# A change to a kernel

A Trainium2 kernel in raw Bass. Each change is traced through the code before it is run; then its result is given, and at the end why.

## The inputs

From the reference program:

~~~python
D_MODEL = 2048
BATCH = 1
SEQ = 256
DEPTH = 1
DEC_BATCH = 8
DEC_SEQ = 1
PAST_LEN = 2048
PAGE_SIZE = 128
D_MIX = D_MODEL
W_LRU = D_MIX // 2
W_SSD = D_MIX - W_LRU
LRU_HEADS = 16
LRU_BLOCK = W_LRU // LRU_HEADS
LRU_C = 8.0
SSD_HEAD_DIM = 64
SSD_HEADS = W_SSD // SSD_HEAD_DIM
SSD_GROUPS = 2
SSD_HPG = SSD_HEADS // SSD_GROUPS
SSD_STATE = 128
SSD_CHUNK = 128
CONV_W = 4
SSD_CONV_DIM = W_SSD + 2 * SSD_GROUPS * SSD_STATE
IN_COLS = 2 * W_LRU + W_SSD + SSD_CONV_DIM + SSD_HEADS
D_FF = 5632
N_MOD = 9
EPS = 1e-6
kernel_name = "hymba_style_rglru_ssd_macaron_decoder_step"
~~~

The reference program's inputs, by name, type and shape:

~~~text
x_prompt: float32 [1, 256, 2048]
x_sample: float32 [8, 1, 2048]
c_prompt: float32 [1, 2048]
c_sample: float32 [8, 2048]
state_lru_h: float32 [1, 8, 1024]
state_lru_conv: float32 [1, 8, 3, 1024]
state_ssm: float32 [1, 8, 16, 64, 128]
state_ssd_conv: float32 [1, 8, 3, 1536]
w_ada: float32 [1, 2048, 18432]
b_ada: float32 [1, 18432]
g_ffn1: float32 [1, 2048]
w_up1: float32 [1, 2048, 11264]
w_down1: float32 [1, 5632, 2048]
g_mix: float32 [1, 2048]
w_in: float32 [1, 2048, 4624]
lru_conv_w: float32 [1, 4, 1024]
lru_conv_b: float32 [1, 1024]
lru_wa: float32 [1, 16, 64, 64]
lru_ba: float32 [1, 1024]
lru_wi: float32 [1, 16, 64, 64]
lru_bi: float32 [1, 1024]
lru_lambda: float32 [1, 1024]
ssd_conv_w: float32 [1, 4, 1536]
ssd_conv_b: float32 [1, 1536]
ssd_dt_bias: float32 [1, 16]
ssd_A_log: float32 [1, 16]
ssd_D: float32 [1, 16]
ssd_norm_g: float32 [1, 1024]
w_out: float32 [1, 2048, 2048]
g_ffn2: float32 [1, 2048]
w_up2: float32 [1, 2048, 11264]
w_down2: float32 [1, 5632, 2048]
w_ada_f: float32 [2048, 4096]
b_ada_f: float32 [4096]
g_final: float32 [2048]
~~~

## The kernel

This version passes the check below. Parts that the changes do not touch are left out, as marked.

~~~python
from contextlib import ExitStack
import concourse.bass as bass
from concourse import mybir
F32 = mybir.dt.float32
F32R = mybir.dt.float32r
ALU = mybir.AluOpType
ACT = mybir.ActivationFunctionType
AX_X = mybir.AxisListType.X
P = 128
D = 2048
KD = D // P
NT = 256
NB = 8
COLS = NT + NB
FF = 5632
KF = FF // P
NCHUNK = 2
KC = KF // NCHUNK
# ... lines 19 to 24 stand in the diff
NHEAD = 16
NSTATE = 128
CW = 4
CONV_C = W + 2 * 2 * NSTATE
KX = CONV_C // P
IN_COLS = 2 * W + W + CONV_C + NHEAD
EPS = 1e-6
PAIR = 256
PIECE = 4 * PAIR
# ... lines 34 to 36 left out
SH1, SC1, G1, SH2, SC2, G2, SH3, SC3, G3, SHF, SCF = range(11)
# ... lines 38 to 47 left out
PIECES = {
# ... lines 49 to 64 left out
    at, copies, row = {}, [], 0
    for name, n in blocks:
        at[name] = row
        done = 0
# ... lines 69 to 76 left out
C_TILES = -(-(9 * KD) // P)
E_TILES = 4
# ... lines 79 to 86 left out
OUT_AT, OUT_COPIES, OUT_TILES, OUT_ROWS = packed(OUT_BLOCKS)
class Chain:
    def __init__(self, eng, sem):
        self.eng, self.sem, self.n = eng, sem, 0
# ... lines 91 to 94 left out
    def wait(self, n=None):
        self.eng.wait_ge(self.sem, self.n if n is None else n)
    def link(self, ins):
        self.add(ins)
        self.wait()
def build(nc, ins, outs):
    with ExitStack() as ctx:
        def sb(name, shape, dt=F32):
            return ctx.enter_context(nc.sbuf_tensor(name, shape, dt))
        def sem(name):
            return ctx.enter_context(nc.semaphore(name))
        x = sb("x", [P, KD, COLS])
        h_hi = sb("h_hi", [P, KD, COLS], F32R)
        h_lo = sb("h_lo", [P, KD, COLS], F32R)
        raw = sb("raw", [P, 4, 2 * PIECE])
        w_hi = sb("w_hi", [P, 4, PIECE], F32R)
        w_lo = sb("w_lo", [P, 4, PIECE], F32R)
        small = sb("small", [P, ROW_TILES * P])
        mods = sb("mods", [P, 11, KD, 9])
        gain = sb("gain", [P, KD, 9])
        ident = sb("ident", [P, P])
        tri = sb("tri", [P, P])
        ones = sb("ones", [P, P])
        cT = sb("cT", [P, KD, 32])
        eps = sb("eps", [P, 1])
        rstd = sb("rstd", [P, COLS])
        sumsq = sb("sumsq", [P, 2, COLS])
        part = sb("part", [P, 2, COLS])
        part2 = sb("part2", [P, 2, COLS])
        samp = sb("samp", [P, KD, NB])
        silu_g = sb("silu_g", [P, 2, COLS])
        ntile = sb("ntile", [P, 4, NT])
# ... lines 127 to 132 left out
        def layout(entries):
            at, made = base, []
            for name, shape, dt in entries:
                made.append(nc.alloc_sbuf_tensor_at(name, shape, dt, offset=at))
                size = 4
                for n in shape[1:]:
                    size *= n
                at += -(-size // 32) * 32
            assert at <= base + room, (entries[0][0], at - base, room)
            return made
        ada, act_hi, act_lo = layout([
# ... lines 144 to 156 stand in the diff
         gates_w, th, rec, dA, spt, sp2, sp3, sp4, lam2, half_b, exp_a, cst, decl, tot, cdf, dfeat,
         dts_f, dcs_f, xsdt, zs, later, ident_r, ncs) = layout([
# ... lines 159 to 183 left out
        main = ctx.enter_context(nc.psum_tensor("main", [P, 4, 512], F32))
        b4, b5, b6, b7 = (ctx.enter_context(nc.psum_tensor(f"b{n}", [P, 512], F32))
# ... lines 186 to 192 stand in the diff
        drained = [sem("drained_even"), sem("drained_odd")]
        ada_used, ada_copied = sem("ada_used"), sem("ada_copied")
        ada_turned, mod_ready = sem("ada_turned"), sem("mod_ready")
# ... lines 196 to 202 stand in the diff
        aff_ready, hhi_ready, h_ready = sem("aff_ready"), sem("hhi_ready"), sem("h_ready")
        act_chain, dve_chain, pool_chain = sem("act_chain"), sem("dve_chain"), sem("pool_chain")
# ... lines 205 to 231 left out
        w_ada = ins["w_ada"][0].rearrange("(k p) n -> p k n", p=P)
# ... lines 233 to 240 left out
        def smallcol(name, n, at=0):
            return small[:, ROW_AT[name] + at:ROW_AT[name] + at + n]
        g_of = {n: smallcol(n, KD) for n in ("g_ffn1", "g_mix", "g_ffn2", "g_final")}
        plan = []
# ... lines 245 to 251 stand in the diff
                plan.append(("down", s, DNS // 2, 2, e, o, (f, c)))
                s, e, o = s + DNS, e + DNS // 2, o + DNS // 2
# ... lines 254 to 259 left out
        for what, n, at in (("xbc", KX // 4 - 1, S_DT + 1), ("lru", S_Z - S_LRU, S_LRU),
                            ("z", S_OUT - S_Z, S_Z), ("out", S_FF2 - S_OUT, S_OUT)):
# ... lines 262 to 269 left out
        for at, every, groups in ((UPS + 1, 2, 2), (UPS + DNS - 3, 1, UPS + 3), (2 * UPS + DNS, 2, 3),
                                  (S_FF2 + 2, 2, 3), (S_FF2 + UPS, 2, 4), (S_FF2 + UPS + DNS, 2, 4)):
# ... lines 272 to 284 left out
        for a in range(3 * KD, 11 * KD):
            if step_of[a] in GAP_STEPS:
                at = step_of[a] - (2 if a % 4 < 2 else 1)
            else:
                at = max(step_of[a - 4] + 1, step_of[a] - 1)
            loads_at.setdefault(at, []).append(a)
        def stream(n):
            q, i = divmod(n, UPS)
# ... lines 293 to 303 stand in the diff
        E_DT = [g[4] for g in plan if g[0] == "dt"][0]
        XBC_AT = [(g[1], g[4], g[5]) for g in plan if g[0] == "xbc"]
# ... lines 306 to 312 stand in the diff
        PIECE_KIND = {"up": "full", "down": "down", "dt": "dt", "xbc": "full", "lru": "full",
                      "z": "full", "out": "full"}
# ... lines 315 to 317 left out
        def at_step(seg, i, k):
            kind, s0_, _, per, e0, o0, _ = seg
# ... lines 320 to 349 left out
        def quarter_unit(u):
            q, pair = divmod(u, UPS)
            return [w_up[0][:, 4 * q:4 * q + 4, at + pair * PAIR:at + (pair + 1) * PAIR] for at in (0, FF)]
# ... lines 353 to 359 stand in the diff
            return raw[:, m // 2, first * wide:(first + n) * wide]
        def split_view(t, m, kind):
# ... lines 362 to 377 left out
        def row_copies(eng, copies, landed):
            for name, r, tile, at, m in copies:
                dst = rowbuf[at:at + m, tile, :] if tile < E_TILES else latebuf[at:at + m, tile - E_TILES, :]
                eng.dma_start(dst, rows_of(name)[r:r + m, :]).then_inc(landed, 16)
        def y_bank(n):
            return b4[:, :] if n % 5 == 2 else main[:, (0, 1, None, 2, 3)[n % 5], :]
# ... lines 384 to 390 stand in the diff
                if v > 3:
                    yield (v // 8, v % 8, "full") if v < 2 * UNITS else (UPS, v - 2 * UNITS, "down")
        block = ctx.enter_context(nc.Block())
        @block.sync
        def _(sp):
            def ada_load(a):
                vec, k = divmod(a, KD)
                sp.wait_ge(ada_used, a - 3)
                if vec >= SHF:
                    src = w_ada_f[:, k, (vec - SHF) * D:(vec - SHF + 1) * D]
                else:
# ... lines 402 to 425 stand in the diff
                if u % 4 == 2:
                    for a in loads_at.get(u // 4, ()):
                        ada_load(a)
            for n, seg in enumerate(plan):
                kind, s_first, _, per, _, _, what = seg
                for i, _ in turns(seg):
                    for k in range(per):
                        s = at_step(seg, i, k)[0]
                        for j in range(4):
                            sp.wait_ge(lo_done, s * 8 + (2 * j - 6))
# ... lines 436 to 536 left out
        def _(act):
            ch = Chain(act, act_chain)
# ... lines 539 to 545 stand in the diff
            def pieces_ahead(s, j, kind, nxt):
                for m in (2 * j + 3, 2 * j + 4):
# ... lines 548 to 551 left out
                    elif nxt is not None:
                        hi_piece(s + 1, m - 8, nxt)
# ... lines 554 to 572 stand in the diff
            def norm_hi(shift, a0, s, inserts):
                for k in range(KD):
                    act.wait_ge(aff_ready, a0 + (2 + k if k else 1))
                    A(h_hi[:, k, 0:NT], ntile[:, k % 4, :], ACT.Identity,
                      bias=mods[:, shift, k, 0:1]).then_inc(hhi_ready, 1)
                    if k == 0:
                        act.wait_ge(aff_ready, a0 + 2)
                        A(h_hi[:, :, NT:COLS], samp[:, :, :], ACT.Copy).then_inc(hhi_ready, 1)
                    if k in inserts:
                        hi_piece(s, inserts[k], "full")
# ... lines 583 to 601 stand in the diff
                act.wait_ge(piece_used, 8 * step + (8 if par else 4))
                if idx < 2:
# ... lines 604 to 608 left out
                A(windows(r)[:, :, :, CW - 1], main[:, 2 * par:2 * par + 2, NT:COLS], ACT.Copy).then_inc(drained[par], 1)
                act.wait_ge(drained[par], before + 1)
# ... lines 611 to 656 left out
            def act_tasks(kind, t, j):
# ... lines 658 to 750 left out
                if kind == "out":
                    if u == 2:
                        act.wait_ge(out_turned, 2)
                        A(outrow[:, 0:4, :], b5[:, :].rearrange("p (a n) -> p a n", n=P), ACT.Copy)
                        A(outrow[:, 4, :], b6[:, 0:P], ACT.Copy).then_inc(out_rows_ready, 1)
                        act.wait_ge(out_rows_ready, 1)
                        for name, r, tile, at, m in OUT_COPIES:
                            dst = outs[name].rearrange({3: "a b c -> (a b c)", 4: "a b c d -> (a b c d)"}[
                                len(outs[name].shape)]).rearrange("(r p) -> r p", p=P)
                            act.dma_start(dst[r:r + m, :], outrow[at:at + m, tile, :]).then_inc(stored, 16)
                        act.wait_ge(prep_done, 3)
                        act.dma_start(outs["ssm_prompt"][0, 0].rearrange("(t q) p n -> (q p) t n", q=2),
                                      s0[:, :, :]).then_inc(stored, 16)
                if kind == "out" and u == 15:
# ... lines 765 to 771 stand in the diff
                    hi_piece(s, m, kind)
                if pair == 8 and q < QS - 1:
# ... lines 774 to 776 left out
                if q == 0:
                    act.wait_ge(piece_used, 2 * u + 1)
                    A(acc_g[:, two, :], main[:, 0:2, 0:COLS], ACT.Copy).then_inc(drained[0], 1)
# ... lines 780 to 794 stand in the diff
                kind, s_first, count, per, _, _, what = seg
                nxt = last_kind(n)
                for i, last in turns(seg):
                    for k in range(per):
                        s, e_, o_, par = at_step(seg, i, k)
                        follows = nxt if last and k == per - 1 else PIECE_KIND[kind]
                        for j in range(4):
                            if s == S_OUT - 1 and j == 3:
                                for t in range(KW):
                                    if t % 4 == 0:
                                        act.wait_ge(piece_used, 8 * S_OUT - 3 + t // 4)
# ... lines 806 to 828 left out
        def _(dve):
            ch = Chain(dve, dve_chain)
            TT, TS, STT = dve.tensor_tensor, dve.tensor_scalar, dve.scalar_tensor_tensor
            def lo_piece(s, m, kind):
                v = s * 8 + m
                dve.wait_ge(hi_done, v + 1)
                TT(split_view(w_lo, m, kind), raw_piece(m, kind),
                   split_view(w_hi, m, kind).bitcast(F32), ALU.subtract).then_inc(lo_done, 1)
# ... lines 837 to 846 left out
            def mod_place(vec):
# ... lines 848 to 854 left out
                ins_.then_inc(mod_ready, 1)
            def quarter_place(q):
                dve.wait_ge(ada_turned, q + 1)
                src = b4[:, 0:PAIR].rearrange("p (c v h r) -> p c v h r", c=2, v=2, h=2)
                for v in range(2):
                    for c in range(2):
                        k = slice(4 * q + c, 4 * q + c + 3, 2)
# ... lines 862 to 899 stand in the diff
                            g_of[name].unsqueeze(2).to_broadcast([P, KD, 9]), ALU.add, ALU.mult))
            def make_gate(vec, factor):
                dve.wait_ge(mod_ready, vec + 3)
# ... lines 903 to 958 left out
            def place(b):
# ... lines 960 to 965 left out
                elif b < 2 + KD // 2:
                    k = 2 * (b - 2)
                    ins_ = dve.tensor_copy(x[:, k:k + 2, 0:NT], bank[:, :].rearrange("p (k n) -> p k n", k=2))
                elif b == 2 + KD // 2:
                    ins_ = dve.tensor_copy(small[:, E_TILES * P:(E_TILES + 4) * P], bank[:, :])
                else:
# ... lines 972 to 1004 stand in the diff
                elif idx > 6:
                    dve.wait_ge(ix_ready, idx - 6)
                    dve.wait_ge(gate_made, 2 * (idx - 6))
            def conv_tile(idx, j, marks, w):
                tap, _ = conv_params(idx, j)
# ... lines 1010 to 1079 left out
            def dve_tasks(kind, t, j, s, o_, e_):
# ... lines 1081 to 1202 left out
                if kind == "z" and u == 7:
# ... lines 1204 to 1225 left out
                    dve.wait_ge(mod_ready, G2 + 3)
                    ch.link(dve.memset(sumsq[:, :, :], 0.0))
                if kind == "out" and j in ((1, 3) if t else (2, 3)):
                    par = j // 2 if t else j - 2
                    done = 8 * s + (8 if par else 4 if t else 6)
                    add_branch(G2, done, par, (e_, o_)[par], 2 * (2 * t + par), True, u == 15)
                if kind == "out" and u == 13:
                    make_gain(SC3, "g_ffn2")
# ... lines 1234 to 1240 stand in the diff
                for s, m, kind in pieces[:-1]:
                    lo_piece(s, m, kind)
                if q:
                    dve.wait_ge(piece_used, 2 * u + 1)
                    TT(acc_g[:, two, :], acc_g[:, two, :], main[:, 0:2, 0:COLS], ALU.add).then_inc(drained[0], 1)
                for s, m, kind in pieces[-1:]:
                    lo_piece(s, m, kind)
                if pair == 9 and q < QS - 1:
                    quarter_place(q + 1)
# ... lines 1250 to 1256 stand in the diff
                    mod_place(G1)
                if q:
# ... lines 1259 to 1265 stand in the diff
                    TT(act_lo[:, two, :], part[:, :, :], act_hi[:, two, :].bitcast(F32),
                       ALU.subtract).then_inc(act_ready, 1)
            for n, seg in enumerate(plan):
                kind, s_first, count, per, _, _, what = seg
# ... lines 1270 to 1331 left out
        def _(pe):
            MM = nc.tensor.matmul
            def turn(out, src):
                return nc.tensor.transpose(out, src, ident[:, :])
            def column_to_rows(out, col, stop=True):
                return MM(out, col.to_broadcast([P, P]), ident[:, :], is_transpose=True, start=True, stop=stop)
            def turn_part(out, src, rows=P):
                return MM(out, src, ident[0:rows, 0:rows], start=True, stop=True)
            def ada_product(a):
# ... lines 1341 to 1347 left out
                last.then_inc(ada_used, 1)
            def quarter_product(q, i, slot):
                if i == 0:
                    pe.wait_ge(*((mod_ready, q) if q else (c_ready, 1)))
                for kk in range(2):
                    for j in range(4):
                        last = MM(b4[32 * j:32 * j + 32, 0:PAIR], cT[:, 2 * i + kk, :],
# ... lines 1355 to 1360 stand in the diff
                if q is not None:
                    quarter_product(q, i, n % 4)
                    return
                for j in range(4):
                    last = MM(b7[32 * j:32 * j + 32, :], cT[:, i, :], ada[:, n % 4, j * 512:(j + 1) * 512],
                              start=i == 0, stop=i == KD - 1, tile_position=(0, 32 * j))
                last.then_inc(ada_used, 1)
            def ada_turn(vec):
                pe.wait_ge(ada_copied, vec + 3)
# ... lines 1370 to 1373 left out
            def quarter_turn(q):
                pe.wait_ge(ada_copied, q + 1)
                for c in range(2):
                    last = turn(b4[:, c * P:(c + 1) * P], ada_sum[:, c * P:(c + 1) * P])
                last.then_inc(ada_turned, 1)
            def sumsq_total(n):
                pe.wait_ge(sumsq_ready, n)
                MM(b6[:, 0:COLS], ones[:, :], sumsq[:, 0, :], start=True, stop=False)
                MM(b6[:, 0:COLS], ones[:, :], sumsq[:, 1, :], start=False, stop=True).then_inc(sumsq_spread, 1)
# ... lines 1383 to 1414 left out
            def rows_batch(b):
                bank = (b5, b6)[b % 2]
                if b >= 2:
                    pe.wait_ge(rows_placed, b - 1)
                if b == 0:
                    pe.wait_ge(consts_ready, 1)
                    pe.wait_ge(c_rows, C_ROWS)
                    for tile in range(C_TILES):
                        last = turn(bank[:, tile * P:(tile + 1) * P], rowbuf[:, tile, :])
                elif b == 1:
                    pe.wait_ge(early_rows, EARLY_ROWS)
                    for tile in range(C_TILES, E_TILES):
                        last = turn(bank[:, (tile - C_TILES) * P:(tile - C_TILES + 1) * P], rowbuf[:, tile, :])
                elif b < 2 + KD // 2:
                    pe.wait_ge(x_rows, 32)
                    k = 2 * (b - 2)
                    for kk in range(2):
                        for c in range(2):
                            last = turn(bank[:, kk * NT + c * P:kk * NT + (c + 1) * P],
                                        xrows[:, c, (k + kk) * P:(k + kk + 1) * P])
                else:
                    pe.wait_ge(late_rows, LATE_ROWS)
                    pe.wait_ge(std_ready, 1)
                    at = E_TILES + 4 * (b - 2 - KD // 2)
                    for n, tile in enumerate(range(at, min(at + 4, ROW_TILES))):
                        rows = min(P, ROWS - tile * P)
                        last = (turn if rows == P else turn_part)(
                            bank[:, n * P:n * P + rows], latebuf[0:rows, tile - E_TILES, :], *([rows] if rows < P else []))
                    if b == 3 + KD // 2:
# ... lines 1444 to 1466 stand in the diff
                        pe.wait_ge(h_ready, k + 1)
                    for half in range(2):
                        cols = slice(kk * PAIR + half * P, kk * PAIR + half * P + P)
                        out = main[:, 2 * g + half, 0:COLS]
                        wh, wl = w_hi[:, m, cols], w_lo[:, m, cols]
# ... lines 1472 to 1474 left out
                last.then_inc(piece_used, 1)
# ... lines 1476 to 1559 left out
            def pe_tasks(kind, t, j, e_):
# ... lines 1561 to 1602 left out
                if kind == "out" and u == 1:
                    pe.wait_ge(captured, 10)
                    pe.wait_ge(h_captured, 4)
                    for tile in range(OUT_TILES):
                        bank = (b5, b6)[tile // 4]
                        if tile == 4:
                            pe.wait_ge(std_ready, 3)
                        last = turn(bank[:, (tile % 4) * P:(tile % 4 + 1) * P], outcol[:, tile * P:(tile + 1) * P])
                        if tile == 3 or tile == OUT_TILES - 1:
                            last.then_inc(out_turned, 1)
# ... lines 1613 to 1619 stand in the diff
                if pair == 8 and q < QS - 1:
                    quarter_turn(q + 1)
# ... lines 1622 to 1707 left out
def kernel(**inputs):
# ... lines 1709 to 1713 left out
    arrays, ins, outs = {}, {}, {}
# ... lines 1715 to 1717 left out
        ins[name] = nc.dram_tensor(f"in_{name}", a.shape, _mybir.dt.from_np(a.dtype), kind="ExternalInput").ap()
    for name, shape in _OUTS:
        outs[name] = nc.dram_tensor(f"out_{name}", shape, _mybir.dt.float32, kind="ExternalOutput").ap()
# ... lines 1721 to 1723 left out
~~~

## The check

Each version is built for the chip and then run in the instruction-level simulator with its race detector on. The run must end, and the outputs must be finite and agree with the reference within bounds. A version can fail by a data race, a semaphore race, a deadlock, NaN or inf, wrong values, a read of memory that it has not written, or a refusal by the build. The simulator fills memory that was never written with NaN and refuses most reads of bytes that still belong to an earlier tile. The race detector takes semaphore waits and drains, with what follows from them, as order. Queue order serves between TensorE's matmuls and transposes, except in the row-tile case below; on another engine it does not order a compute instruction's write after an earlier compute instruction's read, whatever the distance. It also counts as data races, when nothing orders them, two engines on one PSUM bank and 32-partition quadrant, reads included; two matmuls from different row tiles of one tiling mode into one bank and quadrant; and two Pool instructions in which different Q7 cores both read or both write the same 16 partitions, the cores being counted from each operand's start partition. A wait on an engine's compute instruction covers its earlier compute instructions. Most reads of SBUF or PSUM bytes last written under another tensor's name are refused, padding included.

## Change 1, to the kernel above

~~~diff
--- before.py
+++ after.py
@@ -19,6 +19,7 @@
 UPS = KC // 2
 QS = KD // 4
 UNITS = QS * UPS
+NA = 6
 DNS = KD // 2
 W = 1024
 KW = W // P
@@ -144,13 +145,14 @@
             ("ada", [P, 4, D], F32), ("act_hi", [P, KC, COLS], F32R), ("act_lo", [P, KC, COLS], F32R)])
         ada_sum = outcol[:, 0:512]
         gap_sum = silu_g.rearrange("p a n -> p (a n)")[:, 0:512]
-        _, first, rowbuf = layout([
-            ("ada_s", [P, 4, D], F32), ("first", [P, 4, D], F32), ("rowbuf", [P, E_TILES, P], F32)])
+        _, rowbuf = layout([("ada_s", [P, 4, D], F32), ("rowbuf", [P, E_TILES, P], F32)])
         xrows = raw[:, 2:4, :]
         latebuf = mods[:, 5:11, :, :].rearrange("p a k r -> p (a k r)")[
             :, 0:(ROW_TILES - E_TILES) * P].rearrange("p (t n) -> p t n", n=P)
         _, acc_g, acc_u = layout([
             ("ada_a", [P, 4, D], F32), ("acc_g", [P, KC, COLS], F32), ("acc_u", [P, KC, COLS], F32)])
+        token_sums = part2[:, 0, 0:4].rearrange("p (a c) -> p a c", c=2)
+        squares_out = acc_u.rearrange("p a n -> p (a n)")[:, 0:2 * D].rearrange("p (c n) -> p c n", c=2)
         shift_row, yrows, ysrow = layout([
             ("shift_row", [P, D], F32), ("yrows", [P, 2, D], F32), ("ysrow", [P, P], F32)])
         (xbc, out_l, cin, cfull, cval, xdt, xdec, btok, cbm, s0, s0t, state, spread_b, spread_c,
@@ -186,7 +188,11 @@
                           for n in range(4, 8))
         w_landed = [sem(f"w_landed{j}") for j in range(4)]
         ada_landed = [sem(f"ada_landed{j}") for j in range(4)]
-        first_landed = [sem(f"first_landed{j}") for j in range(4)]
+        first_copied, first_turned, first_placed = sem("first_copied"), sem("first_turned"), sem("first_placed")
+        token_squared = sem("token_squared")
+        token_std, token_rstd, token_spread, row_rstd = (
+            sem(n) for n in ("token_std", "token_rstd", "token_spread", "row_rstd"))
+        gate_half = sem("gate_half")
         u_landed = [sem(f"u_landed{j}") for j in range(4)]
         hi_done, lo_done = sem("hi_done"), sem("lo_done")
         piece_used = sem("piece_used")
@@ -196,7 +202,6 @@
         act_ready = sem("act_ready")
         consts_ready = sem("consts_ready")
         c_rows, x_rows, early_rows, late_rows = (sem(n) for n in ("c_rows", "x_rows", "early_rows", "late_rows"))
-        xs_placed, square_made, square_added = sem("xs_placed"), sem("square_made"), sem("square_added")
         silu_made = sem("silu_made")
         rows_turned, rows_placed, c_ready = sem("rows_turned"), sem("rows_placed"), sem("c_ready")
         sumsq_ready, sumsq_spread, std_ready = sem("sumsq_ready"), sem("sumsq_spread"), sem("std_ready")
@@ -245,7 +250,7 @@
         def ffn_plan(f, s, e, o):
             for c in range(NCHUNK):
                 if (f, c) == (0, 0):
-                    s, e, o = s + UPS, e + UNITS, o + UNITS
+                    s, e, o = s + UPS, e + UNITS + NA, o + UNITS + NA
                 else:
                     plan.append(("up", s, UPS, 1, e, o, (f, c)))
                     s, e, o = s + UPS, e + UPS, o + UPS
@@ -293,11 +298,17 @@
             if q == QS - 1:
                 return None, 3 * (QS - 1) + i
             return (q + 1, i) if i < 8 else (None, 3 * q + i - 8)
-        group_at = {UPS * q + i: range(UPS * q + i - 1, UPS * q + i + 1) for q in range(QS) for i in (1, 3, 5, 7)}
+        group_at = {UPS * q + i: range(UPS * q + i - 1, UPS * q + i + 1) for q in range(1, QS) for i in (1, 3, 5, 7)}
         group_at.update({UPS * q + 10: range(UPS * q + 8, UPS * q + 11) for q in range(QS - 1)})
-        group_at.update({38: range(37, 39), 40: range(39, 40)})
-        assert [n for u in sorted(group_at) for n in group_at[u]] == list(range(40))
-        slot_landed, stream_landed = [32] * 4, []
+        group_at.update({6: range(4, 6), 7: range(6, 8), 38: range(37, 39), 40: range(39, 40)})
+        group_after_part = {8: range(0, 2), 11: range(2, 4)}
+        groups = [group_after_part[w] for w in sorted(group_after_part)] + [group_at[u] for u in sorted(group_at)]
+        assert [n for g in groups for n in g] == list(range(40))
+        stream_loads = {}
+        for n in range(40):
+            at = n + 4 if n < 4 or n >= 8 else (7, 8, 8, 9)[n - 4]
+            stream_loads.setdefault(at, []).append(n)
+        slot_landed, stream_landed = [64] * 4, []
         for n in range(40):
             slot_landed[n % 4] += 16 if stream(n)[0] is None else 32
             stream_landed.append(slot_landed[n % 4])
@@ -306,7 +317,7 @@
         Z_AT = [(g[1], g[4], g[5]) for g in plan if g[0] == "z"]
         XL_AT = [(g[1], g[4]) for g in plan if g[0] == "lru"]
         DRAIN_GL = [g[5] for g in plan if g[0] == "lru"][0]
-        N1 = QS * 5
+        N1 = QS * 5 + 1
         N2 = N1 + KD + 1
         S_LAST = S_END - DNS
         GROUPS = [(g, c) for g in range(4) for c in range(2)]
@@ -353,7 +364,18 @@
         def quarter_columns(q, i, v):
             return w_ada[:, 2 * i:2 * i + 2, v * D + q * 512:v * D + (q + 1) * 512]
         def quarter_slot(i):
-            return (ada, first)[i // 4][:, i % 4, :].rearrange("p (v k n) -> p v k n", k=2, v=2)
+            return ada[:, i, :].rearrange("p (v k n) -> p v k n", k=2, v=2)
+        w_up_parts = ins["w_up1"][0].rearrange("(k p) (g n) -> p k g n", p=P, g=2)
+        def landings(s, m):
+            own = m if s < UPS else m - m % 2
+            return 16 * (s + 1) + 16 * len([t for t in range(s + 1) if 8 * t + own < 2 * NA])
+        def part_source(w):
+            e, u = divmod(w, NA)
+            return w_up_parts[:, 2 * e:2 * e + 2, :, u * PAIR:(u + 1) * PAIR]
+        def eighth_columns(e, i, v):
+            return w_ada[:, 4 * i:4 * i + 4, v * D + e * 256:v * D + (e + 1) * 256]
+        def eighth_slot(i):
+            return ada[:, i, :].rearrange("p (v k n) -> p v k n", k=4, v=2)
         def raw_piece(m, kind):
             n, wide = PIECES[kind][m], WIDE[kind]
             first = PIECES[kind][m - 1] if m % 2 else 0
@@ -384,7 +406,6 @@
         def item_place(n):
             q, i = n // 4, n % 4
             return 4 * (q // 2) + i, slice(4 * (q % 2), 4 * (q % 2) + 4)
-        FIRST_PIECES = {3: (1, 2, 3)}
         LATE_COPIES = [c for c in ROW_COPIES if c[2] >= E_TILES]
         def unit_pieces(u):
             for v in (2 * u + 3, 2 * u + 4):
@@ -402,24 +423,43 @@
                     src = w_ada[:, k, vec * D:(vec + 1) * D]
                 sp.dma_start(ada[:, k % 4, :], src).then_inc(ada_landed[k % 4], 16)
             row_copies(sp, [c for c in ROW_COPIES if c[2] < C_TILES], c_rows)
-            for i in range(8):
+            def eighth_load(e, i):
+                if e:
+                    sp.wait_ge(ada_used, i + 1)
                 for v in range(2):
-                    sp.dma_start(quarter_slot(i)[:, v], quarter_columns(0, i, v)).then_inc(
-                        (ada_landed, first_landed)[i // 4][i % 4], 16)
-            for u in range(UNITS):
-                if u == 2:
+                    sp.dma_start(eighth_slot(i)[:, v], eighth_columns(e, i, v)).then_inc(ada_landed[i], 16)
+            def part_load(w):
+                if w >= 8:
+                    sp.wait_ge(lo_done, w - 7)
+                dst = raw[:, w // 2 % 4, (w % 2) * PIECE:(w % 2 + 1) * PIECE].rearrange(
+                    "p (k g n) -> p k g n", k=2, g=2)
+                for g in range(2):
+                    sp.dma_start(dst[:, :, g, :], part_source(w)[:, :, g, :]).then_inc(
+                        (w_landed, u_landed)[w % 2][w // 2 % 4], 16)
+            for i in range(4):
+                eighth_load(0, i)
+            part_load(0)
+            part_load(1)
+            for i in range(4):
+                eighth_load(1, i)
+                if i == 2:
                     sp.wait_ge(rows_turned, 2 + KD // 2)
-                n = u - 4
-                if 0 <= n < 40:
-                    sp.wait_ge(ada_used, n + (5 if n >= 4 else 1))
+                    sp.wait_ge(token_std, 1)
+                part_load(2 + i)
+            for u in range(NA // 2, UNITS):
+                for n in stream_loads.get(u, ()):
+                    sp.wait_ge(ada_used, n + 5)
                     q, i = stream(n)
                     if q is None:
                         sp.dma_start(ada[:, n % 4, :], w_ada[:, i, G1 * D:(G1 + 1) * D]).then_inc(ada_landed[n % 4], 16)
                     else:
                         for v in range(2):
                             sp.dma_start(quarter_slot(n % 4)[:, v], quarter_columns(q, i, v)).then_inc(ada_landed[n % 4], 16)
-                if u >= 4:
-                    sp.wait_ge(lo_done, 2 * u - 6)
+                if u < NA:
+                    part_load(2 * u)
+                    part_load(2 * u + 1)
+                    continue
+                sp.wait_ge(lo_done, 2 * u - 6)
                 for g, src in enumerate(quarter_unit(u)):
                     dst = raw[:, u % 4, g * PIECE:(g + 1) * PIECE].rearrange("p (k n) -> p k n", k=4)
                     sp.dma_start(dst, src).then_inc((w_landed, u_landed)[g][u % 4], 16)
@@ -539,7 +579,7 @@
             A = nc.scalar.activation
             def hi_piece(s, m, kind):
                 v = s * 8 + m
-                act.wait_ge((u_landed if s < UPS and m % 2 else w_landed)[m // 2], s * 16 + 16)
+                act.wait_ge((u_landed if s < UPS and m % 2 else w_landed)[m // 2], landings(s, m))
                 if v >= 4:
                     act.wait_ge(piece_used, v - 3)
                 A(split_view(w_hi, m, kind), raw_piece(m, kind), ACT.Copy).then_inc(hi_done, 1)
@@ -554,19 +594,28 @@
             def ada_copy(vec):
                 act.wait_ge(ada_used, vec * KD + KD)
                 A((gap_sum if vec == SC3 else ada_sum)[:, :], (b7 if vec == G1 else b4)[:, :], ACT.Copy).then_inc(ada_copied, 1)
+            def first_copy(e):
+                act.wait_ge(ada_used, 4 * e + 4)
+                A(ada_sum[:, 0:P], b4[:, 0:P], ACT.Copy).then_inc(ada_copied if e else first_copied, 1)
+            def first_hi(e):
+                act.wait_ge(aff_ready, 3 * e + 1)
+                ks = slice(2 * e, 2 * e + 2)
+                A(h_hi[:, ks, NT:COLS], samp[:, ks, :], ACT.Copy).then_inc(hhi_ready, 1)
+                for k in range(2 * e, 2 * e + 2):
+                    act.wait_ge(aff_ready, e + k + 2)
+                    A(h_hi[:, k, 0:NT], ntile[:, k, :], ACT.Identity,
+                      bias=mods[:, SH1, k, 0:1]).then_inc(hhi_ready, 1)
             def quarter_copy(q):
-                act.wait_ge(ada_used, 8 + UPS * q if q == 0 else 8 + UPS * (q - 1) + 8)
+                act.wait_ge(ada_used, 8 + UPS * (q - 1) + 8)
                 A(ada_sum[:, 0:PAIR], b4[:, 0:PAIR], ACT.Copy).then_inc(ada_copied, 1)
-            def quarter_hi(q, inserts):
+            def quarter_hi(q):
                 ks = slice(4 * q, 4 * q + 4)
-                act.wait_ge(aff_ready, 5 * q + 1)
+                act.wait_ge(aff_ready, 5 * q + 2)
                 A(h_hi[:, ks, NT:COLS], samp[:, ks, :], ACT.Copy).then_inc(hhi_ready, 1)
                 for kk in range(4):
-                    act.wait_ge(aff_ready, 5 * q + 2 + kk)
+                    act.wait_ge(aff_ready, 5 * q + 3 + kk)
                     A(h_hi[:, 4 * q + kk, 0:NT], ntile[:, kk, :], ACT.Identity,
                       bias=mods[:, SH1, 4 * q + kk, 0:1]).then_inc(hhi_ready, 1)
-                    for m in inserts.get(kk, ()):
-                        hi_piece(0, m, "full")
             def norm_std(n, width):
                 act.wait_ge(sumsq_spread, n)
                 A(rstd[:, :], b6[:, 0:COLS], ACT.Sqrt, bias=eps[:, 0:1], scale=1.0 / width).then_inc(std_ready, 1)
@@ -583,19 +632,24 @@
             for c in range(2):
                 act.dma_start(xrows[:, c, :], ins["x_prompt"][0, c * P:(c + 1) * P, :]).then_inc(x_rows, 16)
             row_copies(act, [c for c in ROW_COPIES if C_TILES <= c[2] < E_TILES], early_rows)
+            act.wait_ge(x_rows, 32)
+            for c in range(2):
+                A(squares_out[:, c, :], xrows[:, c, :], ACT.Square, accum_out=token_sums[:, 0, c:c + 1]).then_inc(token_squared, 1)
             act.wait_ge(rows_placed, 1)
             act.wait_ge(consts_ready, 1)
             A(cT[:, :, 0:9], small[:, 0:9 * KD].rearrange("p (r k) -> p k r", k=KD), ACT.Silu).then_inc(c_ready, 1)
-            for b in range(KD // 2):
-                act.wait_ge(xs_placed, 1)
-                act.wait_ge(rows_placed, 3 + b)
-                if b >= 2:
-                    act.wait_ge(square_added, b - 1)
-                A((part, part2)[b % 2][:, :, :], x[:, 2 * b:2 * b + 2, :], ACT.Square).then_inc(square_made, 1)
-            norm_std(1, D)
-            quarter_copy(0)
+            act.wait_ge(token_squared, 2)
+            A(token_sums[:, 1, :], token_sums[:, 0, :], ACT.Sqrt, bias=eps[:, 0:1],
+              scale=1.0 / D).then_inc(token_std, 1)
+            act.wait_ge(sumsq_spread, 1)
+            A(rstd[:, NT:COLS], b7[:, NT:COLS], ACT.Sqrt, bias=eps[:, 0:1], scale=1.0 / D).then_inc(std_ready, 1)
+            act.wait_ge(token_spread, 1)
+            A(rstd[:, 0:NT], b7[:, 0:NT], ACT.Copy).then_inc(row_rstd, 1)
             hi_piece(0, 0, "full")
-            quarter_hi(0, FIRST_PIECES)
+            first_copy(0)
+            hi_piece(0, 1, "full")
+            first_hi(0)
+            hi_piece(0, 2, "full")
             def conv_first(idx):
                 step, par, before = pair_of_conv(idx)
                 r = idx % 2
@@ -765,7 +819,19 @@
                     hi_piece(S_FF2, 3, "full")
                     norm_std(4, D)
                     norm_hi(SH3, N2 + KW, S_FF2, {})
-            for u in range(UNITS):
+            for w in range(2 * NA):
+                hi_piece((w + 3) // 8, (w + 3) % 8, "full")
+                if w == 3:
+                    first_copy(1)
+                if w < NA:
+                    act.wait_ge(gate_half, w + 1)
+                    A(acc_g[:, 2 * w:2 * w + 2, :], main[:, 0:2, 0:COLS], ACT.Copy).then_inc(drained[0], 1)
+                else:
+                    late = LATE_COPIES[3 * (w - NA):3 * (w - NA) + 3]
+                    row_copies(act, late, late_rows)
+                if w == 4:
+                    first_hi(1)
+            for u in range(NA, UNITS):
                 q, pair = divmod(u, UPS)
                 two = slice(2 * pair, 2 * pair + 2)
                 for s, m, kind in unit_pieces(u):
@@ -780,15 +846,15 @@
                     act.wait_ge(piece_used, 2 * u + 2)
                     A(acc_u[:, two, :], main[:, 2:4, 0:COLS], ACT.Copy).then_inc(drained[1], 1)
                 if pair == 9 and q < QS - 1:
-                    quarter_hi(q + 1, {})
-                if 1 <= u <= 8:
-                    row_copies(act, LATE_COPIES[3 * (u - 1):3 * u], late_rows)
+                    quarter_hi(q + 1)
+                if u in (6, 7):
+                    row_copies(act, LATE_COPIES[3 * u:3 * u + 3], late_rows)
                 if u == 9:
                     row_copies(act, LATE_COPIES[24:], late_rows)
                     for n, name in enumerate(("ssd_dt_bias", "ssd_A_log", "ssd_D")):
                         act.dma_start(heads_row[0:1, n * NHEAD:(n + 1) * NHEAD], ins[name]).then_inc(late_rows, 16)
                 if q == QS - 1:
-                    act.wait_ge(drained[0], u + 1)
+                    act.wait_ge(drained[0], u + NA + 1)
                     act.wait_ge(act_ready, pair)
                     A(silu_g[:, :, :], acc_g[:, two, :], ACT.Silu).then_inc(silu_made, 1)
             for n, seg in enumerate(plan):
@@ -862,38 +928,57 @@
                         bias = smallcol("b_ada", KD, v * KD)[:, k].unsqueeze(2).to_broadcast([P, 2, 9])
                         ins_ = TT(mods[:, v, k, :], src[:, c, v, :, 0:9], bias, ALU.add)
                 ins_.then_inc(mod_ready, 1)
-            def quarter_gain(q, scaled_ahead=False):
+            def first_place(e):
+                dve.wait_ge(*((ada_turned, 1) if e else (first_turned, 1)))
+                ks = slice(2 * e, 2 * e + 2)
+                src = b4[:, 0:P].rearrange("p (v h r) -> p v h r", v=2, h=2)
+                for v in range(2):
+                    bias = smallcol("b_ada", KD, v * KD)[:, ks].unsqueeze(2).to_broadcast([P, 2, 9])
+                    ins_ = TT(mods[:, v, ks, :], src[:, v, :, 0:9], bias, ALU.add)
+                done = mod_ready if e else first_placed
+                ins_.then_inc(done, 1)
+                dve.wait_ge(done, 1)
+                ch.link(STT(gain[:, ks, :], mods[:, SC1, ks, :], 1.0,
+                            g_of["g_ffn1"][:, ks].unsqueeze(2).to_broadcast([P, 2, 9]), ALU.add, ALU.mult))
+            def first_aff(e):
+                ks = slice(2 * e, 2 * e + 2)
+                ch.link(TT(samp[:, ks, :], samp[:, ks, :], gain[:, ks, 1:9], ALU.mult))
+                TT(samp[:, ks, :], samp[:, ks, :], mods[:, SH1, ks, 1:9], ALU.add).then_inc(aff_ready, 1)
+                for k in range(2 * e, 2 * e + 2):
+                    STT(ntile[:, k, :], x[:, k, 0:NT], gain[:, k, 0:1], rstd[:, 0:NT],
+                        ALU.mult, ALU.mult).then_inc(aff_ready, 1)
+            def first_lo(e):
+                ks = slice(2 * e, 2 * e + 2)
+                dve.wait_ge(hhi_ready, 3 * e + 1)
+                TT(h_lo[:, ks, NT:COLS], samp[:, ks, :], h_hi[:, ks, NT:COLS].bitcast(F32), ALU.subtract)
+                for k in range(2 * e, 2 * e + 2):
+                    dve.wait_ge(hhi_ready, e + k + 2)
+                    STT(h_lo[:, k, 0:NT], ntile[:, k, :], mods[:, SH1, k, 0:1],
+                        h_hi[:, k, 0:NT].bitcast(F32), ALU.add, ALU.subtract).then_inc(h_ready, 1)
+            def quarter_gain(q):
                 ks = slice(4 * q, 4 * q + 4)
                 dve.wait_ge(mod_ready, q + 1)
                 ch.link(STT(gain[:, ks, :], mods[:, SC1, ks, :], 1.0,
                             g_of["g_ffn1"][:, ks].unsqueeze(2).to_broadcast([P, 4, 9]), ALU.add, ALU.mult))
-                if not scaled_ahead:
-                    ch.link(TT(samp[:, ks, :], x[:, ks, NT:COLS],
-                               rstd[:, NT:COLS].unsqueeze(1).to_broadcast([P, 4, NB]), ALU.mult))
+                ch.link(TT(samp[:, ks, :], x[:, ks, NT:COLS],
+                           rstd[:, NT:COLS].unsqueeze(1).to_broadcast([P, 4, NB]), ALU.mult))
                 ch.link(TT(samp[:, ks, :], samp[:, ks, :], gain[:, ks, 1:9], ALU.mult))
                 TT(samp[:, ks, :], samp[:, ks, :], mods[:, SH1, ks, 1:9], ALU.add).then_inc(aff_ready, 1)
-            def quarter_aff(q, kks=range(4)):
-                if q:
-                    dve.wait_ge(h_ready, 4 * q)
-                for kk in kks:
+            def quarter_aff(q):
+                dve.wait_ge(h_ready, 4 * q)
+                for kk in range(4):
                     k = 4 * q + kk
                     STT(ntile[:, kk, :], x[:, k, 0:NT], gain[:, k, 0:1], rstd[:, 0:NT],
                         ALU.mult, ALU.mult).then_inc(aff_ready, 1)
-            def quarter_lo(q, inserts, aff_between=False):
+            def quarter_lo(q):
                 ks = slice(4 * q, 4 * q + 4)
-                dve.wait_ge(hhi_ready, 5 * q + 1)
+                dve.wait_ge(hhi_ready, 5 * q + 2)
                 TT(h_lo[:, ks, NT:COLS], samp[:, ks, :], h_hi[:, ks, NT:COLS].bitcast(F32), ALU.subtract)
-                if aff_between:
-                    quarter_aff(q, range(1, 2))
                 for kk in range(4):
                     k = 4 * q + kk
-                    dve.wait_ge(hhi_ready, 5 * q + 2 + kk)
+                    dve.wait_ge(hhi_ready, 5 * q + 3 + kk)
                     STT(h_lo[:, k, 0:NT], ntile[:, kk, :], mods[:, SH1, k, 0:1],
                         h_hi[:, k, 0:NT].bitcast(F32), ALU.add, ALU.subtract).then_inc(h_ready, 1)
-                    for m in inserts.get(kk, ()):
-                        lo_piece(0, m, "full")
-                    if aff_between and kk == 0:
-                        quarter_aff(q, range(2, 4))
             def make_gain(vec, name):
                 dve.wait_ge(mod_ready, vec + 3)
                 ch.link(STT(gain[:, :, :], mods[:, vec, :, :], 1.0,
@@ -972,33 +1057,31 @@
                     dve.tensor_copy(heads[:, :, :], bank[:, 448:448 + 3 * NHEAD].rearrange("p (a h) -> p a h", a=3))
                     ins_ = dve.tensor_copy(small[:, (E_TILES + 4) * P:ROWS], bank[:, 0:ROWS - (E_TILES + 4) * P])
                 ins_.then_inc(rows_placed, 1)
-            def add_square(b):
-                dve.wait_ge(square_made, b + 1)
-                ins_ = TT(sumsq[:, :, :], sumsq[:, :, :], (part, part2)[b % 2][:, :, :], ALU.add)
-                ins_.then_inc(sumsq_ready if b == KD // 2 - 1 else square_added, 1)
-                if b < KD // 2 - 1:
-                    dve.wait_ge(square_added, b + 1)
-            ch.link(dve.memset(sumsq[:, :, :], 0.0))
             place(0)
             place(1)
             dve.wait_ge(rows_placed, 2)
-            dve.tensor_copy(x[:, :, NT:COLS], smallcol("x_sample", NB * KD).rearrange(
-                "p (b k) -> p k b", k=KD)).then_inc(xs_placed, 1)
+            ch.link(dve.tensor_copy(x[:, :, NT:COLS], smallcol("x_sample", NB * KD).rearrange(
+                "p (b k) -> p k b", k=KD)))
+            ch.link(TT(samp[:, :, :], x[:, :, NT:COLS], x[:, :, NT:COLS], ALU.mult))
+            dve.tensor_reduce(sumsq[:, 0, NT:COLS], samp[:, :, :].rearrange("p k b -> p b k"),
+                              AX_X, ALU.add).then_inc(sumsq_ready, 1)
             for b in range(KD // 2):
                 place(2 + b)
-                if b:
-                    add_square(b - 1)
-            add_square(KD // 2 - 1)
+                if b == 1:
+                    dve.wait_ge(token_std, 1)
+                    dve.reciprocal(token_sums[:, 0, :], token_sums[:, 1, :]).then_inc(token_rstd, 1)
             dve.wait_ge(std_ready, 1)
-            dve.wait_ge(xs_placed, 1)
-            ch.link(dve.reciprocal(rstd[:, :], rstd[:, :]))
+            ch.link(dve.reciprocal(rstd[:, NT:COLS], rstd[:, NT:COLS]))
             ch.link(TT(samp[:, 0:4, :], x[:, 0:4, NT:COLS],
                        rstd[:, NT:COLS].unsqueeze(1).to_broadcast([P, 4, NB]), ALU.mult))
-            quarter_place(0)
-            quarter_gain(0, scaled_ahead=True)
-            quarter_aff(0, range(1))
             lo_piece(0, 0, "full")
-            quarter_lo(0, FIRST_PIECES, aff_between=True)
+            first_place(0)
+            dve.wait_ge(row_rstd, 1)
+            dve.wait_ge(rows_placed, 2 + KD // 2)
+            first_aff(0)
+            first_lo(0)
+            lo_piece(0, 1, "full")
+            lo_piece(0, 2, "full")
             def conv_free(idx):
                 if 0 < idx <= 6:
                     dve.wait_ge(xbc_ready, idx)
@@ -1234,7 +1317,24 @@
                 if kind == "out" and u == 15:
                     lo_piece(S_FF2, 2, "full")
                     norm(4, SH3, N2 + KD, 3 * KD, S_FF2, {6: 3})
-            for u in range(UNITS):
+            for w in range(2 * NA):
+                if w == 5:
+                    first_lo(1)
+                if w < NA:
+                    lo_piece((w + 3) // 8, (w + 3) % 8, "full")
+                    if w == 4:
+                        first_place(1)
+                        first_aff(1)
+                    dve.wait_ge(piece_used, w + 1)
+                    dve.tensor_copy(acc_u[:, 2 * w:2 * w + 2, :], main[:, 2:4, 0:COLS]).then_inc(drained[1], 1)
+                    continue
+                two = slice(2 * (w - NA), 2 * (w - NA) + 2)
+                dve.wait_ge(gate_half, w + 1)
+                TT(acc_g[:, two, :], acc_g[:, two, :], main[:, 0:2, 0:COLS], ALU.add).then_inc(drained[0], 1)
+                lo_piece((w + 3) // 8, (w + 3) % 8, "full")
+                dve.wait_ge(piece_used, w + 1)
+                TT(acc_u[:, two, :], acc_u[:, two, :], main[:, 2:4, 0:COLS], ALU.add).then_inc(drained[1], 1)
+            for u in range(NA, UNITS):
                 q, pair = divmod(u, UPS)
                 two = slice(2 * pair, 2 * pair + 2)
                 pieces = list(unit_pieces(u))
@@ -1250,7 +1350,7 @@
                     quarter_gain(q + 1)
                     quarter_aff(q + 1)
                 if pair == 10 and q < QS - 1:
-                    quarter_lo(q + 1, {})
+                    quarter_lo(q + 1)
                 if u in (11, 12):
                     place(u - 11 + 2 + KD // 2)
                 if u == 43:
@@ -1259,7 +1359,7 @@
                     dve.wait_ge(piece_used, 2 * u + 2)
                     TT(acc_u[:, two, :], acc_u[:, two, :], main[:, 2:4, 0:COLS], ALU.add).then_inc(drained[1], 1)
                 if q == QS - 1:
-                    dve.wait_ge(drained[1], u + 1)
+                    dve.wait_ge(drained[1], u + NA + 1)
                     dve.wait_ge(silu_made, pair + 1)
                     ch.link(TT(part[:, :, :], silu_g[:, :, :], acc_u[:, two, :], ALU.mult))
                     ch.link(TS(act_hi[:, two, :], part[:, :, :], 1.0, None, ALU.mult))
@@ -1355,6 +1455,19 @@
                                   quarter_slot(slot)[:, j // 2, kk, (j % 2) * PAIR:(j % 2 + 1) * PAIR],
                                   start=i == 0 and kk == 0, stop=i == 7 and kk == 1, tile_position=(0, 32 * j))
                 last.then_inc(ada_used, 1)
+            def eighth_product(e, i):
+                pe.wait_ge(ada_landed[i], 32 * e + 32)
+                if i == 0:
+                    pe.wait_ge(*((first_placed, 1) if e else (c_ready, 1)))
+                for kk in range(4):
+                    for j in range(4):
+                        last = MM(b4[32 * j:32 * j + 32, 0:P], cT[:, 4 * i + kk, :],
+                                  eighth_slot(i)[:, j // 2, kk, (j % 2) * P:(j % 2 + 1) * P],
+                                  start=i == 0 and kk == 0, stop=i == 3 and kk == 3, tile_position=(0, 32 * j))
+                last.then_inc(ada_used, 1)
+            def eighth_turn(e):
+                pe.wait_ge(ada_copied if e else first_copied, 1)
+                turn(b4[:, 0:P], ada_sum[:, 0:P]).then_inc(ada_turned if e else first_turned, 1)
             def stream_product(n):
                 q, i = stream(n)
                 pe.wait_ge(ada_landed[n % 4], stream_landed[n])
@@ -1444,23 +1557,49 @@
                         last = MM(bank[:, 448:448 + 3 * NHEAD], ones[0:1, :], heads_row[0:1, :], start=True, stop=True)
                 last.then_inc(rows_turned, 1)
             rows_batch(0)
-            for i in range(8):
-                if i == 7:
-                    sumsq_total(1)
-                pe.wait_ge((ada_landed, first_landed)[i // 4][i % 4], 32)
-                quarter_product(0, i, i)
-                if i == 0:
-                    rows_batch(1)
-                if 1 <= i <= 4:
-                    rows_batch(2 * i)
-                    rows_batch(2 * i + 1)
-            quarter_turn(0)
+            rows_batch(1)
+            rows_batch(2)
+            rows_batch(3)
+            eighth_product(0, 0)
+            pe.wait_ge(sumsq_ready, 1)
+            MM(b7[:, NT:COLS], ones[:, :], sumsq[:, 0, NT:COLS], start=True, stop=True).then_inc(sumsq_spread, 1)
+            rows_batch(4)
+            rows_batch(5)
+            eighth_product(0, 1)
+            pe.wait_ge(token_rstd, 1)
+            for c in range(2):
+                last_mm = column_to_rows(b7[:, c * P:(c + 1) * P], token_sums[:, 0, c:c + 1])
+            last_mm.then_inc(token_spread, 1)
+            rows_batch(6)
+            rows_batch(7)
+            eighth_product(0, 2)
+            rows_batch(8)
+            rows_batch(9)
+            eighth_product(0, 3)
+            eighth_turn(0)
+            def part_piece(w):
+                e, u = divmod(w, NA)
+                pe.wait_ge(lo_done, w + 1)
+                for g in range(2):
+                    if w:
+                        pe.wait_ge(drained[g], w)
+                    for kk in range(2):
+                        k = 2 * e + kk
+                        if u == 0 and g == 0:
+                            pe.wait_ge(h_ready, k + 1)
+                        for half in range(2):
+                            cols = slice((2 * kk + g) * PAIR + half * P, (2 * kk + g) * PAIR + half * P + P)
+                            out = main[:, 2 * g + half, 0:COLS]
+                            wh, wl = w_hi[:, w % 4, cols], w_lo[:, w % 4, cols]
+                            MM(out, wh, h_hi[:, k, :], start=kk == 0, stop=False)
+                            MM(out, wh, h_lo[:, k, :], start=False, stop=False)
+                            last = MM(out, wl, h_hi[:, k, :], start=False, stop=kk == 1)
+                    last.then_inc((gate_half, piece_used)[g], 1)
             def unit_piece(u, g):
                 q, pair = divmod(u, UPS)
                 m = (2 * u + g) % 4
                 pe.wait_ge(lo_done, 2 * u + g + 1)
-                if u:
-                    pe.wait_ge(drained[g], u)
+                pe.wait_ge(drained[g], u + NA)
                 for kk in range(4):
                     k = 4 * q + kk
                     if pair == 0:
@@ -1613,7 +1752,16 @@
                 if kind == "out" and u == 15:
                     pe.wait_ge(out_rows_ready, 1)
                     sums_and_products(4, S_FF2)
-            for u in range(UNITS):
+            for w in range(2 * NA):
+                part_piece(w)
+                if w in (0, 2):
+                    eighth_product(1, w)
+                    eighth_product(1, w + 1)
+                if w == 3:
+                    eighth_turn(1)
+                for n in group_after_part.get(w, ()):
+                    stream_product(n)
+            for u in range(NA, UNITS):
                 q, pair = divmod(u, UPS)
                 unit_piece(u, 0)
                 unit_piece(u, 1)
~~~

### Trace

1. Hunks in order.
- `NA = 6`.
- `first` leaves the layout, so `rowbuf` now starts right after `ada_s`.
- New views: `token_sums` in `part2`, `squares_out` in `acc_u`.
- New semaphores `first_*`, `token_*`, `row_rstd`, `gate_half`; `first_landed`, `xs_placed` and `square_*` removed.
- Drain offsets gain `NA`; stream groups, `stream_loads`, `slot_landed` base 64; `N1 = 21`.
- `landings`, `part_source`, `eighth_*` helpers.
- SP: eighth and part loads into `ada` and `raw`.
- ACT: `first_copy`, `first_hi`, token squares, `rstd` from `b7`, a 12-trip `w` loop.
- DVE: `first_place/aff/lo`, new prologue, `w` loop.
- PE: `eighth_product/turn`, `b7` matmuls, `part_piece`, `w` loop.

2. Constants: KC=22, UPS=11, QS=4, UNITS=44, COLS=264.

3. Where does `rowbuf` now lie? All layouts start at `base`. `ada` takes 4·2048·4 = 32768 bytes. `rowbuf` was at base+65536, behind `first`, and is now at base+32768..34816. `acc_g` starts at base+32768 and is 22·264·4 = 23232 bytes long. `acc_u` spans base+56000..79232. So `rowbuf` overlaps `acc_g[:, 0:2, :]` (2112 bytes). `squares_out` covers base+56000..72384, which no longer meets `rowbuf`.

4. Is the first `acc_g` write ordered after the `rowbuf` reads? PE reads `rowbuf` in `rows_batch(0)` and `rows_batch(1)`. ACT writes `acc_g[:, 0:2, :]` at w=0 after `act.wait_ge(gate_half, 1)`, which a later PE matmul increments. A wait on an engine's compute instruction covers its earlier compute instructions, so the reads are finished. The late copies go to `latebuf`, since `tile >= E_TILES`. Closed.

5. `squares_out` against `acc_u`: ACT writes 16384 bytes, incrementing `token_squared`. DVE first writes `acc_u[:, 0:2, :]` at w=0. Earlier, DVE waits `token_std ≥ 1`, which comes from the ACT Sqrt issued after both squares. The later ACT copies into `acc_u` (u=6..10, pairs 6 and 7 inside the overlap) follow ACT's own `token_squared ≥ 2` wait. No conflict.

6. `xrows = raw[:, 2:4, :]`. `part_load(w)` writes `raw[:, w//2%4, ...]`; w=4 is the first into slot 2. It is issued at i=2 after `rows_turned ≥ 10` (PE reads) and `token_std ≥ 1` (ACT reads). Both readers are covered.

7. Landing counts. Each part load adds 32. w=0 gives `w_landed[0]`=32; `landings(0,0)` = 16+16 = 32. w=1 gives `u_landed[0]`=32, and `landings(0,1)` = 32. w=8 brings `w_landed[0]` to 64; `landings(1,0)` = 32+32 = 64. w=11 brings `u_landed[1]` to 64; `landings(1,3)` = 64. Unit u=6 (v=12, s=1, m=4, slot 2) adds 16 to 32; `landings(1,4)` = 32+16 = 48. These agree. `part_load(8)` waits `lo_done ≥ 1`, after the DVE read of piece 0, itself behind `hi_done`. Unit 6 waits `lo_done ≥ 6`, freeing pieces 4 and 5 in slot 2.

8. `piece_used` counts: one per `part_piece`, 12 in all, equal to 6 units × 2, so unit 6 keeps `2u+1 = 13`. `hi_piece` v waits `piece_used ≥ v-3`; it increments after g=1, which ends both groups' reads of slot w%4. ACT issues pieces 0..2, then w+3 = 3..14, then `unit_pieces(6)` = 15, 16. DVE's lo pieces follow the same list, without gaps.

9. `drained[0]`: ACT increments at w=0..5, DVE at w=6..11. `drained[1]`: DVE throughout the `w` loop. PE waits `drained[g] ≥ w`, and `≥ u+6 = 12` at u=6. Can different increments meet one wait? DVE's increment at w=6 waits `gate_half ≥ 7`, which PE gives only after `drained[0] ≥ 6`, so the increments form a chain. ACT's increment at u=6 follows PE's wait for 12 likewise. ACT reads banks 0 and 1 of `main` while PE writes banks 2 and 3: different banks. DVE's add into `acc_g[:, 0:2]` follows ACT's copy through that chain.

10. Does the `w` loop deadlock? `part_piece(0)` needs `lo_done ≥ 1` and `h_ready ≥ 1, 2`. DVE: `lo_piece(0,0)`, `first_place(0)` (needs `first_turned`, from PE `eighth_turn(0)` after ACT `first_copy(0)` at `ada_used ≥ 4`), `first_aff(0)`, `first_lo(0)`. ACT does `hi_piece(0,1)` before `first_hi(0)`; its load is issued before any SP wait. `hi_piece(0,2)` needs part 2, issued after `ada_used ≥ 1`. SP's i=3 waits `ada_used ≥ 4`. `eighth_product(1,2..3)` at w=2 brings `ada_used` to 8 before ACT's `first_copy(1)` at w=3; ACT there first runs piece 6 (`piece_used ≥ 3`, part 6 loaded at u=3 without waits). PE `eighth_turn(1)` follows. DVE w=4: lo piece 7 needs ACT's hi 7 (`piece_used ≥ 4`), then `first_place(1)`. ACT w=4 copies, then `first_hi(1)` waits `aff_ready` 4, 5, 6. DVE gives them before its w=4 drain. `first_lo(1)` at w=5 supplies `h_ready` 3, 4 for w=6. No cycle.

11. Stream loads. n=0..2 load at u=4..6 waiting `ada_used ≥ 5..7`; n=3 and n=4 at u=7, with n=4 waiting 9, given by `stream_product(0)` after w=8. Parts 8..11 and unit 6 are issued by then; n=3 precedes n=4. n=5, 6 at u=8 wait 10 and 11 (after w=8, w=11); unit 7's load is already out. n=7 at u=9 waits 12, also from w=11. Products 4, 5 run at u=6, and 6, 7 at u=7. `quarter_copy(1)` waits 16 = 8+8. `quarter_product(1,0)` waits `mod_ready ≥ 1`, from `first_place(1)`, after DVE's read of `b4`. Consistent.

12. `b4` and `ada_sum`: `eighth_product(1,0)` waits `first_placed`. `first_copy(1)` rewrites `ada_sum` after `ada_used ≥ 8`, covering the first turn. Layout: j = 2v+h lands on columns 32j after the turn, k = 2e+h, matching `(v h r)`.

13. `b7`: PE writes columns 256..264; ACT's Sqrt reads them after `sumsq_spread ≥ 1`. PE then writes `b7[:, 0:256]`, the same bank, after only `pe.wait_ge(token_rstd, 1)`. What does that cover? `token_rstd` comes from the DVE reciprocal, which waited `token_std ≥ 1`. ACT's order is: `token_std` Sqrt, then `wait_ge(sumsq_spread, 1)`, then the `b7` Sqrt (`std_ready`). `token_std` is the earlier instruction, so it does not cover the `b7` read. DVE waits `std_ready` only after all eight `place` calls, later than the reciprocal at b=1.

14. Other PE waits between: `rows_batch(4)`, `(5)` wait `rows_placed ≥ 3, 4`, DVE's places at b=0, 1, before `std_ready`. `eighth_product(0,1)` waits `ada_landed[1] ≥ 32`, loads issued with no wait. PE's own `std_ready` wait sits in the late batches only. In the other direction, ACT's read waits only for the first matmul. The Trainium skill, "PSUM — Partial Sum Buffer", states that two engines on one bank and quadrant collide even on disjoint columns. The transposes into `b7` and ACT's read of `b7[:, NT:COLS]` are unordered.

15. Remaining: `sumsq[:, 0, NT:COLS]` is written before its read; `token_sums` is rewritten by DVE after `token_std`. `accum_out` and the transposing matmul are legal forms. Lines 960 to 965 of `place` are left out; they precede DVE increments that PE waits on, and are not relied on here.

16. Counts and progress hold. The missing order on bank `b7` in steps 13 and 14 is structural, present on every schedule, and lies in the prologue. The forecast is a PSUM bank data race.

Verdict before the run: it fails with a data race (chance of passing: 10 in 100).

### Result

The version failed with a data race.

~~~text
PsumBankConflict: PSUM bank conflict (core 0): PE WRITE(b7) and the earlier Activation READ(b7) both use PSUM bank 7, partitions 0-31, and nothing orders them: the earlier instruction is Activation instruction #15 and engine PE is only synchronized with Activation instructions through #14.
Prior Instruction I-1607 : ACT Activation wait:S[sumsq_spread]>=1 out=[dt.float32@rstd_set+256:[[264, 128], [1, 8]]] in=[dt.float32@b7_set+256:[[512, 128], [1, 8]], dt.float32@eps_set:[[1, 128], [1, 1]], 0.00048828125, 0] func=ActivationFunctionType.Sqrt  update:S[std_ready]++1
Current Instruction I-7880 :  PE Matmult wait:S[token_rstd]>=1 out=[dt.float32@b7_set:[[512, 128], [1, 128]]] in=[dt.float32@ident_set:[[128, 128], [1, 128]], dt.float32@part2_set:[[528, 128], [0, 128]]] start_tensor_calc=True stop_tensor_calc=True is_transpose=True tile_size=(128, 128) tile_position=(0, 0) 
~~~

## Trying a fix

Steps 13 and 14 found it: `I-1607`, the Sqrt reading `b7[:, NT:COLS]`, is unordered with `I-7880`, PE's first transpose into `b7`, which waits only `token_rstd`. A small repair makes PE wait for that read's own increment, `std_ready`; another bank or a moved Sqrt would alter more.

~~~diff
--- before.py
+++ after.py
@@ -1568,4 +1568,5 @@
             eighth_product(0, 1)
             pe.wait_ge(token_rstd, 1)
+            pe.wait_ge(std_ready, 1)
             for c in range(2):
                 last_mm = column_to_rows(b7[:, c * P:(c + 1) * P], token_sums[:, 0, c:c + 1])
~~~

The Sqrt that reads `b7` gives `std_ready` its first increment, so both transposes now follow the read. No cycle appears: that Sqrt needs `sumsq_spread`, which PE's earlier matmul supplies, and ACT waits for `token_spread` only afterwards. The printed counts of `std_ready` stay as they were, and its second increment comes after a later PE total. The main risk is a second fault in the prologue or the part loop that this early stop hid. Chance of passing: 87 in 100.

The patched version passed the check.

The run confirms that the added wait orders both transposes behind the ScalarE read and that the 12-trip part loop passes with it; the patched version was not run on a chip. This cures the fault without order beyond what it needs. PE gives up the chance to start the transposes, and its work behind them, before that read ends. That `std_ready` rises a second time after a later PE total rests partly on a left-out call of `norm_std`.

## Why change 1 failed

Two engines on one PSUM bank and quadrant need an order between them even on disjoint columns; the check counts it, and the Trainium skill, "PSUM — Partial Sum Buffer", states it. Before the change the prologue put its one sum in `b6`, and the printed late branch of `rows_batch`, whose batch 11 uses that bank again, waits for `std_ready`.

On a chip, an overlap would raise `PSUM_COLLISION` and could corrupt the read, by that page (not run).

The trace in hindsight. Steps 13 and 14 decided it, and both hold on the point that matters: the wait reaches ScalarE one instruction short of the `b7` read. One clause of step 14 is false, without effect on the forecast: it has PE wait for `std_ready` in the late batches only, but `pe_tasks` also has `pe.wait_ge(std_ready, 3)`, long after the write to `b7`. The byte spans of steps 3 and 5 and the `landings` values of step 7 recount the same. Step 12 takes for granted that columns 9 to 31 of `cT` are filled, which no printed line shows; step 15 names left-out lines of `place` and does not rely on them. The patched version keeps the rest of the change as it was, and its pass bears out steps 3 to 12 as far as the checker sees.

To carry over. When two engines use one PSUM bank and quadrant, follow the wait before the later access to the exact instruction that it covers on the other engine; disjoint columns still need that order.
